# Layer tail after the expert loop: placement of the next layer's second query-weight split and the stored-row additions on the Vector engine, and the order of waits and products in the last layer's summation on the Tensor engine

A Trainium2 kernel in raw Bass, reviewed for correctness before it was run.

## The reference

~~~python
import math
import jax, jax.numpy as jnp
from jax import lax
import numpy as np
D_MODEL = 1024
BATCH = 1
SEQ = 512
DEPTH = 2
DEC_BATCH = 1
DEC_SEQ = 256
PAST_LEN = 128
HEAD_DIM = 64
N_ATT_HEADS = 8
N_KV_HEADS = 2
ATT_WIDTH = N_ATT_HEADS * HEAD_DIM
KV_WIDTH = N_KV_HEADS * HEAD_DIM
WINDOW = 128
BLOCK = 128
ROT_DIM = HEAD_DIM // 4
ROPE_THETA = 500000.0
MLSTM_WIDTH = D_MODEL - ATT_WIDTH
N_MLSTM_HEADS = 4
MLSTM_HEAD_DIM = MLSTM_WIDTH // N_MLSTM_HEADS
CHUNK = 128
CONV_WIDTH = 3
MIX_WIDTH = ATT_WIDTH + MLSTM_WIDTH
OFF_AQ = 0
OFF_AK = OFF_AQ + ATT_WIDTH
OFF_AV = OFF_AK + KV_WIDTH
OFF_MQ = OFF_AV + KV_WIDTH
OFF_MK = OFF_MQ + MLSTM_WIDTH
OFF_MV = OFF_MK + MLSTM_WIDTH
OFF_MO = OFF_MV + MLSTM_WIDTH
OFF_G = OFF_MO + MLSTM_WIDTH
N_GATE_COLS = 4 * N_MLSTM_HEADS
IN_WIDTH = OFF_G + N_GATE_COLS
N_MEM = 256
N_X_HEADS = 4
X_HEAD_DIM = D_MODEL // N_X_HEADS
N_EXPERTS = 16
N_GROUPS = 4
EXPERTS_PER_GROUP = N_EXPERTS // N_GROUPS
TOP_K = 2
D_FF_EXPERT = 512
MOE_BLOCK = 128
ALPHA = (2.0 * DEPTH) ** 0.25
BETA = (8.0 * DEPTH) ** -0.25
LN_EPS = 1e-5
RMS_EPS = 1e-6
NEG = -1e30
kernel_name = 'hymba_swa_mlstm_shared_router_moe_encoder'
def layer_norm(x, g, b):
    xf = x.astype(jnp.float32)
    mu = jnp.mean(xf, axis=-1, keepdims=True)
    var = jnp.mean(jnp.square(xf - mu), axis=-1, keepdims=True)
    y = (xf - mu) * lax.rsqrt(var + LN_EPS) * g.astype(jnp.float32) + b.astype(jnp.float32)
    return y.astype(x.dtype)
def rms_norm(x, g):
    xf = x.astype(jnp.float32)
    return xf * lax.rsqrt(jnp.mean(jnp.square(xf), axis=-1, keepdims=True) + RMS_EPS) * g.astype(jnp.float32)
def partial_rope(x, pos):
    inv_freq = ROPE_THETA ** (-jnp.arange(0, ROT_DIM, 2, dtype=jnp.float32) / ROT_DIM)
    ang = pos.astype(jnp.float32)[:, None] * inv_freq[None, :]
    cos = jnp.cos(ang)[None, :, None, :]
    sin = jnp.sin(ang)[None, :, None, :]
    xr = x[..., :ROT_DIM].astype(jnp.float32)
    x1, x2 = xr[..., :ROT_DIM // 2], xr[..., ROT_DIM // 2:]
    rot = jnp.concatenate([x1 * cos - x2 * sin, x2 * cos + x1 * sin], axis=-1).astype(x.dtype)
    return jnp.concatenate([rot, x[..., ROT_DIM:]], axis=-1)
def windowed_gqa(q, k, v, sink):
    B, S = q.shape[0], q.shape[1]
    nb = S // BLOCK
    G = N_ATT_HEADS // N_KV_HEADS
    qb = q.reshape(B, nb, BLOCK, N_KV_HEADS, G, HEAD_DIM)
    def band(t):
        tp = jnp.pad(t.reshape(B, nb, BLOCK, N_KV_HEADS, HEAD_DIM), ((0, 0), (1, 1), (0, 0), (0, 0), (0, 0)))
        return jnp.concatenate([tp[:, :-2], tp[:, 1:-1], tp[:, 2:]], axis=2)
    kw, vw = band(k), band(v)
    s = jnp.einsum('bnqhgd,bnkhd->bnhgqk', qb, kw, preferred_element_type=jnp.float32) * (1.0 / math.sqrt(HEAD_DIM))
    q_off = jnp.arange(BLOCK)[:, None]
    k_off = jnp.arange(3 * BLOCK)[None, :] - BLOCK
    in_band = jnp.abs(k_off - q_off) <= WINDOW
    k_abs = jnp.arange(nb)[:, None] * BLOCK + k_off
    in_seq = (k_abs >= 0) & (k_abs < S)
    mask = in_band[None, :, :] & in_seq[:, None, :]
    s = jnp.where(mask[None, :, None, None], s, NEG)
    sink_l = sink.astype(jnp.float32).reshape(N_KV_HEADS, G)[None, None, :, :, None, None]
    m = jnp.maximum(jnp.max(s, axis=-1, keepdims=True), sink_l)
    p = jnp.exp(s - m)
    denom = jnp.sum(p, axis=-1, keepdims=True) + jnp.exp(sink_l - m)
    o = jnp.einsum('bnhgqk,bnkhd->bnqhgd', (p / denom).astype(v.dtype), vw)
    return o.reshape(B, S, ATT_WIDTH)
def mlstm_chunkwise(q, k, v, ig, lf):
    B, H, S, D = q.shape
    nc = S // CHUNK
    qc = q.reshape(B, H, nc, CHUNK, D)
    kc = k.reshape(B, H, nc, CHUNK, D)
    vc = v.reshape(B, H, nc, CHUNK, D)
    igc = ig.reshape(B, H, nc, CHUNK)
    b = jnp.cumsum(lf.reshape(B, H, nc, CHUNK), axis=-1)
    a = b[..., -1]
    w_log = a[..., None] - b + igc
    g = jnp.max(w_log, axis=-1)
    wk = jnp.exp(w_log - g[..., None])[..., None] * kc
    c_chunk = jnp.einsum('bhnld,bhnle->bhnde', wk, vc)
    n_chunk = jnp.sum(wk, axis=-2)
    def step(carry, inp):
        C, n, m = carry
        a_c, g_c, Cc, nc_ = inp
        m_new = jnp.maximum(a_c + m, g_c)
        f_s = jnp.exp(a_c + m - m_new)
        i_s = jnp.exp(g_c - m_new)
        C_new = f_s[..., None, None] * C + i_s[..., None, None] * Cc
        n_new = f_s[..., None] * n + i_s[..., None] * nc_
        return (C_new, n_new, m_new), (C, n, m)
    init = (jnp.zeros((B, H, D, D), jnp.float32), jnp.zeros((B, H, D), jnp.float32), jnp.zeros((B, H), jnp.float32))
    xs = (jnp.moveaxis(a, 2, 0), jnp.moveaxis(g, 2, 0), jnp.moveaxis(c_chunk, 2, 0), jnp.moveaxis(n_chunk, 2, 0))
    _, (C_in, n_in, m_in) = lax.scan(step, init, xs)
    C_in = jnp.moveaxis(C_in, 0, 2)
    n_in = jnp.moveaxis(n_in, 0, 2)
    m_in = jnp.moveaxis(m_in, 0, 2)
    causal = jnp.tril(jnp.ones((CHUNK, CHUNK), dtype=bool))
    log_d = jnp.where(causal, b[..., :, None] - b[..., None, :] + igc[..., None, :], NEG)
    inter_log = b + m_in[..., None]
    m_t = jnp.maximum(inter_log, jnp.max(log_d, axis=-1))
    dmat = jnp.exp(log_d - m_t[..., None])
    inter_w = jnp.exp(inter_log - m_t)
    sw = jnp.einsum('bhnld,bhnsd->bhnls', qc, kc) * dmat
    num = jnp.einsum('bhnls,bhnsd->bhnld', sw, vc) + inter_w[..., None] * jnp.einsum('bhnld,bhnde->bhnle', qc, C_in)
    den = jnp.sum(sw, axis=-1) + inter_w * jnp.einsum('bhnld,bhnd->bhnl', qc, n_in)
    h = num / jnp.maximum(jnp.abs(den), jnp.exp(-m_t))[..., None]
    return h.reshape(B, H, S, D)
def centred_dwconv(x, w, b):
    C = x.shape[-1]
    y = lax.conv_general_dilated(x, w.reshape(CONV_WIDTH, 1, C).astype(x.dtype), window_strides=(1,),
                                 padding=[(CONV_WIDTH // 2, CONV_WIDTH // 2)],
                                 dimension_numbers=('NWC', 'WIO', 'NWC'), feature_group_count=C)
    return y + b.astype(x.dtype)
def mlstm_group(u_qk, u_v, u_o, u_gates, conv_w, conv_b, gate_bias, norm_g):
    B, S = u_qk.shape[0], u_qk.shape[1]
    qk = jax.nn.silu(centred_dwconv(u_qk, conv_w, conv_b))
    def heads(t):
        return t.reshape(B, S, N_MLSTM_HEADS, MLSTM_HEAD_DIM).transpose(0, 2, 1, 3).astype(jnp.float32)
    q = heads(qk[..., :MLSTM_WIDTH])
    k = heads(qk[..., MLSTM_WIDTH:]) * (MLSTM_HEAD_DIM ** -0.5)
    v = heads(u_v)
    gts = (u_gates + gate_bias).astype(jnp.float32).transpose(0, 2, 1)
    i_f, f_f, i_b, f_b = jnp.split(gts, 4, axis=1)
    h_f = mlstm_chunkwise(q, k, v, i_f, jax.nn.log_sigmoid(f_f))
    fl = lambda t: jnp.flip(t, axis=2)
    h_b = fl(mlstm_chunkwise(fl(q), fl(k), fl(v), fl(i_b), fl(jax.nn.log_sigmoid(f_b))))
    h = (h_f + h_b).transpose(0, 2, 1, 3)
    h = rms_norm(h, norm_g.reshape(N_MLSTM_HEADS, MLSTM_HEAD_DIM)).reshape(B, S, MLSTM_WIDTH)
    return (h * jax.nn.sigmoid(u_o.astype(jnp.float32))).astype(u_o.dtype)
def parallel_mixer(x, pos, w_in, gate_bias, conv_w, conv_b, sink, att_g, mlstm_g, w_out):
    B, S, _ = x.shape
    u = x @ w_in
    aq = partial_rope(u[..., OFF_AQ:OFF_AK].reshape(B, S, N_ATT_HEADS, HEAD_DIM), pos)
    ak = partial_rope(u[..., OFF_AK:OFF_AV].reshape(B, S, N_KV_HEADS, HEAD_DIM), pos)
    av = u[..., OFF_AV:OFF_MQ].reshape(B, S, N_KV_HEADS, HEAD_DIM)
    y_att = rms_norm(windowed_gqa(aq, ak, av, sink), att_g).astype(x.dtype)
    y_ml = mlstm_group(u[..., OFF_MQ:OFF_MV], u[..., OFF_MV:OFF_MO], u[..., OFF_MO:OFF_G], u[..., OFF_G:],
                       conv_w, conv_b, gate_bias, mlstm_g)
    return jnp.concatenate([y_att, y_ml], axis=-1) @ w_out
def memory_cross_attention(x, mem, wq, wkv, wo):
    B, S, _ = x.shape
    M = mem.shape[1]
    q = (x @ wq).reshape(B, S, N_X_HEADS, X_HEAD_DIM)
    kv = mem @ wkv
    k = kv[..., :D_MODEL].reshape(B, M, N_X_HEADS, X_HEAD_DIM)
    v = kv[..., D_MODEL:].reshape(B, M, N_X_HEADS, X_HEAD_DIM)
    s = jnp.einsum('bqhd,bkhd->bhqk', q, k, preferred_element_type=jnp.float32) * (1.0 / math.sqrt(X_HEAD_DIM))
    p = jax.nn.softmax(s, axis=-1).astype(v.dtype)
    o = jnp.einsum('bhqk,bkhd->bqhd', p, v).reshape(B, S, D_MODEL)
    return o @ wo
def route(x2, router_w, router_bias):
    T = x2.shape[0]
    s = jax.nn.sigmoid((x2 @ router_w).astype(jnp.float32))
    sel = (s + router_bias.astype(jnp.float32)).reshape(T, N_GROUPS, EXPERTS_PER_GROUP)
    grp_score = jnp.sum(lax.top_k(sel, TOP_K)[0], axis=-1)
    g_idx = jnp.argmax(grp_score, axis=-1)
    in_group = jnp.take_along_axis(sel, g_idx[:, None, None], axis=1)[:, 0]
    _, local = lax.top_k(in_group, TOP_K)
    e_idx = (g_idx[:, None] * EXPERTS_PER_GROUP + local).astype(jnp.int32)
    w = jnp.take_along_axis(s, e_idx, axis=-1)
    return e_idx, w / jnp.sum(w, axis=-1, keepdims=True)
def grouped_moe(x, router_w, router_bias, w_gate, w_up, w_down):
    B, S, D = x.shape
    T = B * S
    x2 = x.reshape(T, D)
    e_idx, gw = route(x2, router_w, router_bias)
    A = T * TOP_K
    flat_e = e_idx.reshape(A)
    flat_tok = jnp.arange(A, dtype=jnp.int32) // TOP_K
    order = jnp.argsort(flat_e)
    sorted_e = flat_e[order]
    sorted_tok = flat_tok[order]
    counts = jnp.bincount(flat_e, length=N_EXPERTS).astype(jnp.int32)
    padded = (counts + MOE_BLOCK - 1) // MOE_BLOCK * MOE_BLOCK
    pad_end = jnp.cumsum(padded)
    pad_start = pad_end - padded
    start = jnp.cumsum(counts) - counts
    dest = pad_start[sorted_e] + jnp.arange(A, dtype=jnp.int32) - start[sorted_e]
    P = A + N_EXPERTS * MOE_BLOCK
    n_blk = P // MOE_BLOCK
    slot_tok = jnp.full((P,), T, dtype=jnp.int32).at[dest].set(sorted_tok)
    xp = jnp.concatenate([x2, jnp.zeros((1, D), x2.dtype)], axis=0)[slot_tok]
    blk_e = jnp.minimum(jnp.searchsorted(pad_end, jnp.arange(n_blk, dtype=jnp.int32) * MOE_BLOCK, side='right'),
                        N_EXPERTS - 1).astype(jnp.int32)
    def expert_block(args):
        xb, e = args
        h = jax.nn.silu(xb @ w_gate[e]) * (xb @ w_up[e])
        return h @ w_down[e]
    yp = lax.map(expert_block, (xp.reshape(n_blk, MOE_BLOCK, D), blk_e)).reshape(P, D)
    y_assign = yp[dest] * gw.reshape(A)[order][:, None].astype(yp.dtype)
    y = jax.ops.segment_sum(y_assign, sorted_tok, num_segments=T)
    return y.reshape(B, S, D)
def trunk(x, mem, weights):
    (w_in, gate_bias, conv_w, conv_b, attn_sink, attn_norm_g, mlstm_norm_g, w_out, ln1_g, ln1_b,
     wq_mem, wkv_mem, wo_mem, ln2_g, ln2_b, router_w, router_bias, w_gate, w_up, w_down, ln3_g, ln3_b) = weights
    pos = jnp.arange(x.shape[1], dtype=jnp.int32)
    for l in range(DEPTH):
        y = parallel_mixer(x, pos, w_in[l], gate_bias[l], conv_w[l], conv_b[l], attn_sink[l],
                           attn_norm_g[l], mlstm_norm_g[l], w_out[l])
        x = layer_norm(ALPHA * x + y, ln1_g[l], ln1_b[l])
        y = memory_cross_attention(x, mem, wq_mem[l], wkv_mem[l], wo_mem[l])
        x = layer_norm(ALPHA * x + y, ln2_g[l], ln2_b[l])
        y = grouped_moe(x, router_w, router_bias, w_gate[l], w_up[l], w_down[l])
        x = layer_norm(ALPHA * x + y, ln3_g[l], ln3_b[l])
    return x
def setup_inputs(seed: int = 0) -> dict:
    key = jax.random.key(seed)
    ks = jax.random.split(key, 32)
    f32 = jnp.float32
    nrm = lambda k, shape, scale: jax.random.normal(k, shape, f32) * scale
    ig_b = nrm(ks[4], (DEPTH, 2, 1, N_MLSTM_HEADS), 0.1)
    fg_b = jnp.linspace(3.0, 6.0, N_MLSTM_HEADS, dtype=f32)[None, None, None, :] + nrm(ks[5], (DEPTH, 2, 1, N_MLSTM_HEADS), 0.1)
    gate_bias = jnp.concatenate([ig_b, fg_b], axis=2).reshape(DEPTH, N_GATE_COLS)
    return {
        'x_prompt': nrm(ks[0], (BATCH, SEQ, D_MODEL), 1.0),
        'x_sample': nrm(ks[1], (DEC_BATCH, DEC_SEQ, D_MODEL), 1.0),
        'mem_prompt': nrm(ks[2], (BATCH, N_MEM, D_MODEL), 1.0),
        'mem_sample': nrm(ks[3], (DEC_BATCH, N_MEM, D_MODEL), 1.0),
        'w_in': nrm(ks[6], (DEPTH, D_MODEL, IN_WIDTH), D_MODEL ** -0.5),
        'gate_bias': gate_bias,
        'conv_w': nrm(ks[7], (DEPTH, CONV_WIDTH, 2 * MLSTM_WIDTH), CONV_WIDTH ** -0.5),
        'conv_b': nrm(ks[8], (DEPTH, 2 * MLSTM_WIDTH), 0.02),
        'attn_sink': nrm(ks[9], (DEPTH, N_ATT_HEADS), 0.5),
        'attn_norm_g': 1.0 + nrm(ks[10], (DEPTH, ATT_WIDTH), 0.02),
        'mlstm_norm_g': 1.0 + nrm(ks[11], (DEPTH, MLSTM_WIDTH), 0.02),
        'w_out': nrm(ks[12], (DEPTH, MIX_WIDTH, D_MODEL), MIX_WIDTH ** -0.5 * BETA),
        'ln1_g': 1.0 + nrm(ks[13], (DEPTH, D_MODEL), 0.02),
        'ln1_b': nrm(ks[14], (DEPTH, D_MODEL), 0.02),
        'wq_mem': nrm(ks[15], (DEPTH, D_MODEL, D_MODEL), D_MODEL ** -0.5),
        'wkv_mem': nrm(ks[16], (DEPTH, D_MODEL, 2 * D_MODEL), D_MODEL ** -0.5),
        'wo_mem': nrm(ks[17], (DEPTH, D_MODEL, D_MODEL), D_MODEL ** -0.5 * BETA),
        'ln2_g': 1.0 + nrm(ks[18], (DEPTH, D_MODEL), 0.02),
        'ln2_b': nrm(ks[19], (DEPTH, D_MODEL), 0.02),
        'router_w': nrm(ks[20], (D_MODEL, N_EXPERTS), D_MODEL ** -0.5),
        'router_bias': nrm(ks[21], (N_EXPERTS,), 0.01),
        'w_gate': nrm(ks[22], (DEPTH, N_EXPERTS, D_MODEL, D_FF_EXPERT), D_MODEL ** -0.5),
        'w_up': nrm(ks[23], (DEPTH, N_EXPERTS, D_MODEL, D_FF_EXPERT), D_MODEL ** -0.5),
        'w_down': nrm(ks[24], (DEPTH, N_EXPERTS, D_FF_EXPERT, D_MODEL), D_FF_EXPERT ** -0.5 * BETA),
        'ln3_g': 1.0 + nrm(ks[25], (DEPTH, D_MODEL), 0.02),
        'ln3_b': nrm(ks[26], (DEPTH, D_MODEL), 0.02),
    }
def reference(x_prompt, x_sample, mem_prompt, mem_sample, w_in, gate_bias, conv_w, conv_b, attn_sink,
              attn_norm_g, mlstm_norm_g, w_out, ln1_g, ln1_b, wq_mem, wkv_mem, wo_mem, ln2_g, ln2_b,
              router_w, router_bias, w_gate, w_up, w_down, ln3_g, ln3_b):
    weights = (w_in, gate_bias, conv_w, conv_b, attn_sink, attn_norm_g, mlstm_norm_g, w_out, ln1_g, ln1_b,
               wq_mem, wkv_mem, wo_mem, ln2_g, ln2_b, router_w, router_bias, w_gate, w_up, w_down, ln3_g, ln3_b)
    y_prompt = trunk(x_prompt, mem_prompt, weights)
    y_sample = trunk(x_sample, mem_sample, weights)
    return (y_prompt, y_sample)
_drawn_inputs = setup_inputs
def setup_inputs(seed=0):
    import zlib
    import numpy as np
    out = dict(_drawn_inputs(seed))
    spreads = {}
    factors = {'conv_b': 5.183, 'attn_sink': 5.714, 'mlstm_norm_g': 4.483}
    for name, (base, spread) in spreads.items():
        noise = np.random.default_rng([zlib.crc32(name.encode()), seed]).standard_normal(out[name].shape)
        drawn = base * np.exp(spread * noise) if base else spread * noise
        out[name] = __import__('jax').numpy.asarray(drawn.astype(out[name].dtype))
    for name, factor in factors.items():
        out[name] = (out[name] * factor).astype(out[name].dtype)
    return out
~~~

## The kernel before

This version passed the check below.

Parts that the change does not touch are left out, as marked.

~~~python
from contextlib import ExitStack
from collections import namedtuple
import numpy as np
import concourse.bass as bass
from concourse import mybir
F32 = mybir.dt.float32
F32R = mybir.dt.float32r
I32 = mybir.dt.int32
U32 = mybir.dt.uint32
ALU = mybir.AluOpType
ACT = mybir.ActivationFunctionType
AX = mybir.AxisListType
P = 128
DEPTH = 2
D = 1024
KD = D // P
SEQS = (512, 256)
T = sum(SEQS)
NC = T // P
CHUNKS = tuple(n // P for n in SEQS)
BASE = (0, CHUNKS[0])
SEQ_OF = tuple(s for s in range(2) for _ in range(CHUNKS[s]))
HD = 64
NH = 8
NKV = 2
GRP = NH // NKV
ATT = NH * HD
MH = 4
MD = 128
ML = MH * MD
ROT = HD // 4
HALF = ROT // 2
IN_W = 2832
OFF_K, OFF_MQ, OFF_MK, OFF_MV, OFF_MO, OFF_G = 512, 768, 1280, 1792, 2304, 2816
U_Q, U_MQ, U_MK, U_MV, U_MO = range(0, 10, 2)
NG = 16
NMEM = 256
MC = NMEM // P
XH = 4
XD = D // XH
NE = 16
GROUPS = 4
EPG = NE // GROUPS
FF = 512
BLOCKS = (2 * T - NE) // P + NE
XBLOCKS = BLOCKS + 2
EXPERT_ROWS = T
EXPERT_BLOCKS = EXPERT_ROWS // P
ID_COLS = 16
ALPHA = (2.0 * DEPTH) ** 0.25
NEG = -1e30
SLOTS = 3
FAR = 1.0e6
C_ID, C_STRICT, C_ONES, C_MASK = 0, 128, 256, 384
C_TRI = 768
C_SEL = C_TRI + EPG * EPG
C_COS = C_SEL + 8 * P
C_SIN = C_COS + NC * HALF
C_FWD = C_SIN + NC * HALF
C_BWD, C_EPS_LN, C_EPS_RMS, C_ONE = C_FWD + 1, C_FWD + 2, C_FWD + 3, C_FWD + 4
C_STEP = C_FWD + 5
C_IOTA = C_STEP + NC
C_BASE = C_IOTA + XBLOCKS
C_ALL = C_BASE + NE
C_PICK = C_ALL + NC * ID_COLS
C_ROWS = C_PICK + P
M_QT, M_KT, M_KV, M_CONV = 0, 3072, 3840, 5376
M_V = M_CONV + 8 * T
M_ALL = M_V + NC * MH * (MD + 1)
SW_DIR = 1280
HALF_UNIT = 256
KVG = 272
G_HI = M_CONV + 3 * D
G_LO = G_HI + KD * KVG
X_MEM_LO, X_KM, X_MEM_HI = 0, 4096, 8192
X_X2 = X_MEM_HI + 2048
X_P, X_PT = X_X2, X_X2 + 1024
X_W3 = X_PT + 2048
LEAST = -41.4
X_STATS = (50, 58, 84)
Z_S, Z_PT = 0, GRP * 384
Z_R, Z_H = 0, 1024
Z_ALL = 3080
# ... lines 84 to 110 left out
GROUP_ORDER = [(c, n) for c in range(NC) for n in range(NKV)]
STREAM = ([("cv", 4 + j, s) for j in range(4) for s in range(2)] + [("cv", j, s) for j in range(4) for s in range(2)]
          + [(name, c, h) for name in ("v", "o") for h in range(2) for c in range(NC)])
PER_SLOT = [3, 3, 2, 3, 3, 2, 4, 4, 4, 4, 4, 4]
STARTS = [sum(PER_SLOT[:i]) for i in range(13)]
ML_GROUPS = [(h, s) for h in range(MH) for s in range(2)]
X_ITEMS = [(c, hp) for c in range(NC) for hp in range(2)]
OUT_ORDER = ([("yt", c, 1) for c in range(4)] + [("wo", 0, 0), ("wo", 0, 1)] + [("yt", c, 1) for c in (4, 5)]
             + [("wo", 0, c) for c in range(2, NC)] + [("wo", q, c) for q in range(1, 4) for c in range(NC)])
QUARTERS = [[("km", 2 * q), ("km", 2 * q + 1)] for q in range(4)] + [[("vm", q, 0), ("vm", q, 1)] for q in range(4)]
ROUTER_PARTS = ((0, 4), (4, 1), (5, 1))
ROUTER_ORDER = ([("wx", 4, 0), ("wx", 4, 1)] + [("x3", c, h) for c in range(4) for h in range(2)] + [("rl", 0), ("wx", 5, 0),
# ... lines 123 to 155 left out
NSPREAD = 3
FIRST = ([("xn", 0), ("xn", 1), ("kvg", 0), ("kvg", 1), ("xn", 2), ("q", 0), ("q", 1), ("xn", 3)]
# ... lines 158 to 160 left out
SPREAD_BANKS = ((0, 1), (2, 3), (6, 7))
LAST_SPREAD_BANKS = ((0, 1), (2, 3), (4, 7), (5, 6), (0, 1), (2, 3))
# ... lines 163 to 258 left out
TILES, USES_BEFORE_EXPERTS = [], []
# ... lines 260 to 263 left out
UNITS = ([(f"q{h}", ("q", NC - 1)) for h in range(2)] + [(f"mk{h}", ("cv", 5 + 2 * h, 1)) for h in range(2)]
# ... lines 265 to 268 left out
UNIT = {name: n for n, (name, _) in enumerate(UNITS)}
LAST_OF = {key: n for n, (name, key) in enumerate(UNITS)}
SPLITS = {name: n for n, name in enumerate(["kvg"] + [name for name, _ in UNITS] + ["wx3"])}
TURNED = {key: n for n, key in enumerate(
    [("xn", c, h) for c in range(NC) for h in range(2)] + [("yt", c, 0) for c in range(NC)] + [("yt", c, 1) for c in range(NC)]
    + [("x2", c, h) for c in (2, 3, 4, 5, 0, 1) for h in range(2)] + [("ox", cp, m) for cp in range(3) for m in range(4)])}
def build_program(nc, x_prompt, x_sample, memory, w_kvg, w_in, gate_bias, conv_w, conv_b, attn_sink,
# ... lines 276 to 278 left out
    x_rows = nc.dram_tensor("x_rows", [T, D], F32).ap()
    x_home = nc.dram_tensor("x_home", [T, D], F32).ap()
    slot_tokens = nc.dram_tensor("slot_tokens", [NE * EXPERT_ROWS, ID_COLS], F32).ap()
    slots_y = nc.dram_tensor("slots_y", [BLOCKS * P, D], F32).ap()
    with ExitStack() as ctx:
        def sb(name, cols, dt=F32):
            return ctx.enter_context(nc.sbuf_tensor(name, [P, cols], dt))
        def sem(name):
            s = ctx.enter_context(nc.semaphore(name))
# ... lines 288 to 290 left out
        banks = [ctx.enter_context(nc.psum_tensor(f"bank{i}", [P, 512], F32)) for i in range(8)]
        def sb_both(name, cols):
            with nc.sbuf_tensor(name, [P, cols], F32) as plain:
                pass
            return plain, ctx.enter_context(nc.sbuf_tensor(name + "_parts", [P, cols], F32R))
# ... lines 296 to 389 left out
        NS_ = NC * NE
# ... lines 391 to 414 left out
        slot_numbers = y_t[:, 3328:3456]
        def late(c):
            return mix[:, (c - NSPREAD) * D:(c - NSPREAD) * D + D]
        gathered = [sem(f"outputs_gathered{i}") for i in range(len(early))]
# ... lines 419 to 519 left out
        with nc.Block() as block:
            @block.sync
            def _(sp):
# ... lines 523 to 537 left out
                for l in range(DEPTH):
# ... lines 539 to 607 left out
                    if l < DEPTH - 1:
                        now[0] = l + 1
                        sp.wait_ge(moe.g_filled, n_blocks + 1)
                        load_half(sp, l + 1, "q0")
                        sp.wait_ge(moe.u_filled, n_blocks + 1)
                        load_half(sp, l + 1, "q1")
                        for c in range(NC):
                            sp.wait_ge(x_out, 6 * l + c + 1)
                            sp.dma_start(x_home[c * P:(c + 1) * P, :], x[:, c, :]).then_inc(x_kept, 16)
                            if c == 2:
                                sp.wait_ge(moe.y_filled, 2 * n_blocks + 1)
                                load_half(sp, l + 1, "mk0")
                        now[0] = l
# ... lines 621 to 626 left out
            def _(pool):
                nc.gpsimd.memset(zero_rows, 0.0).then_inc(zeros_made, 1)
                for l in range(DEPTH):
# ... lines 630 to 686 left out
                    pool.wait_ge(spread_made, 6 * l + 6)
                    pool.wait_ge(moe.y_stored, 32 * n_blocks)
                    pool.sem_inc(moe.all_stored, 1)
                    pool.wait_ge(moe.all_stored, 1)
                    for i, (c, a) in enumerate(early_rows):
# ... lines 692 to 694 left out
                        gather_outputs(early[i % len(early)], ids[:, c:c + 1], gathered[i % len(early)])
                    pool.wait_ge(moe.y_stored, 32 * n_blocks + 32)
                    pool.sem_inc(moe.all_stored, 1)
                    pool.wait_ge(moe.all_stored, 2)
# ... lines 699 to 706 left out
            def _(act):
                for l in range(DEPTH):
# ... lines 709 to 761 left out
                    if l == 0:
                        for c in range(NC + 2):
# ... lines 764 to 768 left out
                            if c == 1:
                                split("q0")
                                split("q1")
                            if c >= 2:
                                drain_q(c - 2)
# ... lines 774 to 860 left out
                    for g in range(10):
                        if g < 8:
# ... lines 863 to 871 left out
                            for sc in range(n):
                                for d in range(2):
                                    if len(pairs) >= 2 and d == 0:
                                        act.wait_ge(sw_ready, 24 * l + len(pairs) - 1)
                                    if len(pairs) >= 2 and d == 1:
                                        tile_drained(act, pairs[-2])
                                    lo, hi = (sc, n) if d == 0 else (0, sc + 1)
# ... lines 879 to 961 left out
                    for i in range(12):
# ... lines 963 to 976 left out
                        if i:
                            c, hp = X_ITEMS[i - 1]
                            key = ("px", i - 1)
                            tile_filled(act, key)
                            if (i - 1) % 4 == 0 and i > 1:
                                tile_filled(act, ("ox", (i - 1) // 4 - 1, 3))
                            nc.scalar.activation(xpt[:, 2 * hp:2 * hp + 2, :, (c % 2) * P:(c % 2 + 1) * P],
# ... lines 984 to 988 left out
                        if i == 2:
                            split("wx3")
                        if i and (i - 1) % 4 == 3:
                            cross_tail((i - 1) // 4)
                    c, hp = X_ITEMS[11]
# ... lines 994 to 1004 left out
                    for key in ROUTER_ORDER:
                        if key[0] == "wx" and key[2] == 1:
                            ln_scale(xl + key[1])
                        elif key[0] == "x3":
# ... lines 1009 to 1023 left out
                    load_ln(2, ln3_g, ln3_b)
                    if l < DEPTH - 1:
                        load_rows(l + 1)
                        now[0] = l + 1
# ... lines 1028 to 1038 left out
                    act.wait_ge(ids_ready, 1 * l + 1)
                    n_blocks = act.value_load(r_nbi[0:1, 0:1], min_val=NE, max_val=BLOCKS)
                    act.sem_inc(moe.g_ready, 1)
                    act.sem_inc(moe.yl_ready, 1)
                    act.sem_inc(moe.y_stored, 32)
                    by_block = slots_y.rearrange("(b p) d -> b p d", p=P)
                    def expert_block(b, last):
                        y_at = last_yb if last else yb
                        act.wait_ge(moe.h_done, b + 1)
                        act.wait_ge(moe.g_filled, b + 2)
# ... lines 1049 to 1056 left out
                        if last:
                            act.wait_ge(spread_turned, l + 1)
                            nc.scalar.activation(spread_t[:, :], banks[0][:, 0:NSPREAD * P], ACT.Copy).then_inc(spread_ready, 1)
                        if not last:
                            split_part(0, moe.ga_loaded, b + 2)
                        elif l < DEPTH - 1:
                            now[0] = l + 1
                            split("q0")
                            now[0] = l
                        act.wait_ge(moe.y_stored, 32 * b + 32)
                        act.wait_ge(moe.y_filled, 2 * b + 2)
                        nc.scalar.activation(y_at[:, 0:512], banks[5][:, :], ACT.Copy).then_inc(moe.yl_ready, 1)
                        act.wait_ge(moe.yl_ready, b + 2)
                        act.dma_start(by_block[b, :, 0:512], y_at[:, 0:512]).then_inc(moe.y_stored, 16)
                        if not last:
# ... lines 1072 to 1074 left out
                        else:
                            act.wait_ge(moe.y_filled, 2 * b + 3)
                            nc.scalar.activation(y_at[:, 512:D], banks[6][:, :], ACT.Copy).then_inc(moe.yr_ready, 1)
                        act.wait_ge(moe.yr_ready, b + 2)
                        act.dma_start(by_block[b, :, 512:D], y_at[:, 512:D]).then_inc(moe.y_stored, 16)
                        if last and l < DEPTH - 1:
                            now[0] = l + 1
                            split("q1")
                            now[0] = l
                    with act.Fori(0, n_blocks - 1) as b:
                        expert_block(b, False)
                    expert_block(n_blocks - 1, True)
                    act.preload_act_table_set("natural_log_exp_and_others")
                    for c in range(NC + 2):
                        if l < DEPTH - 1 and 1 <= c <= NC:
                            now[0] = l + 1
                            for h in range(2):
                                high_x(("xn", c - 1, h), c - 1, h)
                            now[0] = l
                        if c < NC:
                            ln_scale(12 + c)
                            if l == DEPTH - 1:
                                act.wait_ge(ln_gained, c + 1)
                                o = 40 + 2 * (c % 2)
                                nc.scalar.activation(x[:, c, :], x[:, c, :], ACT.Copy, scale=st[:, o + 1:o + 2]).then_inc(ln_scaled, 1)
                        if l < DEPTH - 1:
                            now[0] = l + 1
                            if c >= 2:
# ... lines 1103 to 1107 left out
            def _(dve):
                for l in range(DEPTH):
# ... lines 1110 to 1134 left out
                    def low_x2(c):
                        for h in range(2):
                            o = (c % 2) * P
                            low(("x2", c, h), x2_lo(c // 2)[:, 4 * h:4 * h + 4, o:o + P], x_hi_at(c, h))
                    def low_weights(name):
                        dve.wait_ge(w_hi, len(SPLITS) * now[0] + SPLITS[name] + 1)
                        if name == "wx3":
# ... lines 1142 to 1156 left out
                    if l == 0:
                        for c in range(NC + 2):
                            if c < NC:
                                low_x(c)
                            if c == 0:
                                low_weights("kvg")
                            if c == 1:
                                low_weights("q0")
                                low_weights("q1")
                                dve.wait_ge(rows_loaded, 4 * 16)
                            if c >= 2:
                                drain_kvg(c - 2)
                        low_weights("mk0")
                        dve.wait_ge(consts_loaded, 16)
                    else:
# ... lines 1172 to 1234 left out
                    def stream_tile(key):
# ... lines 1236 to 1260 left out
                        if i:
                            tile_finish(i - 1)
                            if STREAM[i - 1] in LAST_OF:
                                low_weights(UNITS[LAST_OF[STREAM[i - 1]] + 2][0])
                    dve.wait_ge(taps_loaded, 32 * l + 32)
                    low_weights("mk1")
                    for i in range(13):
                        w = slot_tiles(i)
# ... lines 1269 to 1315 left out
                    tile_finish(len(STREAM) - 1)
                    low_weights(UNITS[LAST_OF[STREAM[-1]] + 2][0])
                    dve.wait_ge(att_rs, 1 * l + 1)
                    for c in range(NC):
# ... lines 1320 to 1414 left out
                    for q in range(4):
                        for c in range(NC):
                            residual_quarter(q, c)
                            if q == 0 and c == 1:
                                low_y(4, 1)
                                low_y(5, 1)
                            if q == 0 and c == 4:
                                for h in range(2):
                                    dve.wait_ge(mem_hi, 2 * l + h + 1)
                                    v.tensor_tensor(memT_lo[:, 4 * h:4 * h + 4, :], mem_raw[:, 4 * h:4 * h + 4, :],
                                                    memT_hi[:, 4 * h:4 * h + 4, :].bitcast(F32), ALU.subtract).then_inc(mem_lo, 1)
                                low_weights("wo2")
                            if q in (1, 2) and c == 3:
                                low_weights(("wo3", "kv0")[q - 1])
                            if q == 3:
                                for qq in range(4):
# ... lines 1431 to 1433 left out
                                if c == 1:
                                    low_weights("kv1")
                    for q in range(8):
                        if q == 7:
                            for c in range(2, NC):
                                low_x2(c)
                        low_weights(UNITS[UNIT["kv0"] + q + 2][0])
                    for c in range(2):
                        low_x2(c)
                    for n in range(4):
                        low_weights(UNITS[UNIT["wq0"] + n + 2][0])
                    def cross_max(i):
                        o = X_STATS[i % 3]
# ... lines 1447 to 1462 left out
                    for i in range(12):
# ... lines 1464 to 1466 left out
                        if i == 1:
                            low_weights("wx2")
                        if i == 2:
                            low_weights("wx3")
                        if i % 4 == 3:
                            cp = i // 4
# ... lines 1473 to 1553 left out
                    dve.sem_inc(moe.h_done, 1)
                    dve.sem_inc(moe.yr_ready, 1)
                    residual_ln(NC + 4, 4, "wx")
                    choose(0)
# ... lines 1558 to 1634 left out
                    step(v.tensor_tensor(r_stored_ids, r_stored, sa, ALU.add))
                    for c in range(NSPREAD):
                        v.tensor_scalar(spread_rows[c], slot_numbers, r_last_slot[:, c:c + 1], gw[:, NC + c:NC + c + 1],
                                        ALU.is_equal, ALU.mult).then_inc(spread_made, 1)
                    for c in range(NSPREAD, NC):
                        v.tensor_scalar(late_scale[c], ident, gw[:, NC + c:NC + c + 1], None, ALU.mult).then_inc(spread_made, 1)
                    n_blocks = dve.value_load(r_nbi[0:1, 0:1], min_val=NE, max_val=BLOCKS)
                    if l < DEPTH - 1:
                        now[0] = l + 1
                        low_weights("kvg")
                        now[0] = l
                    def add_stored(i):
                        c, a = early_rows[i]
                        w = (gw, r_gw_stored)[a][:, c:c + 1]
                        dve.wait_ge(gathered[i % len(early)], gathers_into(l, i))
                        v.scalar_tensor_tensor(out=x[:, c, :], in0=early[i % len(early)], scalar=w, in1=x[:, c, :],
                                               op0=ALU.mult, op1=ALU.add).then_inc(combined, 1)
                        dve.wait_ge(combined, 9 * l + i + 1)
                    def expert_block(b, last):
                        dve.wait_ge(moe.g_ready, b + 2)
                        dve.wait_ge(moe.ul_filled, b + 1)
                        v.tensor_tensor(hb[:, 0:256], gact[:, 0:256], banks[3][:, 0:256], ALU.mult).then_inc(moe.hl_done, 1)
                        dve.wait_ge(moe.u_filled, b + 2)
                        v.tensor_tensor(hb[:, 256:512], gact[:, 256:512], banks[7][:, 0:256], ALU.mult).then_inc(moe.h_done, 1)
                        if not last:
                            low_block_xT(b + 1)
                            low_part(0, 4 * b + 5)
                        else:
                            now[0] = l + 1
                            if l < DEPTH - 1:
                                low_weights("q0")
                            dve.wait_ge(x_scaled, 6 * l + 6)
                            for i in range(6):
                                add_stored(i)
                            if l < DEPTH - 1:
                                low_weights("q1")
                            now[0] = l
                        if not last:
                            dve.wait_ge(moe.y_stored, 32 * b + 32)
                            dve.wait_ge(moe.y_filled, 2 * b + 3)
                            v.tensor_copy(yb[:, 512:D], banks[6][:, :]).then_inc(moe.yr_ready, 1)
                            low_part(1, 4 * b + 6)
                            low_part(2, 4 * b + 7)
                            low_part(3, 4 * b + 8)
                    with dve.Fori(0, n_blocks - 1) as b:
                        expert_block(b, False)
                    expert_block(n_blocks - 1, True)
                    dve.wait_ge(ln_rows_loaded[2], 32 * l + 32)
                    def combine(c):
                        xc = x[:, c, :]
                        if l == DEPTH - 1:
                            if c >= 2:
                                dve.wait_ge(ln_scaled, c - 1)
                            o = 40 + 2 * (c % 2)
                            stats = st[:, 70:82]
                            for h in range(2):
                                tile_filled(dve, ("sq", c, h))
                                step(v.bn_stats(stats[:, 6 * h:6 * h + 6], bank_of(("sq", c, h))[:, :]))
                            v.bn_aggr(st[:, o:o + 2], stats).then_inc(ln_var, 1)
                            own(ln_var)
                            return
                        if c < NSPREAD:
                            now[0] = l + 1
                            for h in range(2):
# ... lines 1699 to 1704 left out
                        else:
                            dve.wait_ge(gathered_late[c], l * 16 + 16)
                            step(v.scalar_tensor_tensor(out=xc, in0=late(c), scalar=gw[:, NC + c:NC + c + 1],
                                                        in1=xc, op0=ALU.mult, op1=ALU.add))
                        ln_stats(2 * NC + c, c)
# ... lines 1710 to 1715 left out
                        for h in range(2):
                            v.scalar_tensor_tensor(out=x[:, c, 512 * h:512 * h + 512], in0=bank_of(("sq", c, h))[:, :],
                                                   scalar=st[:, o:o + 1], in1=lng[:, 512 * h:512 * h + 512],
                                                   op0=ALU.subtract, op1=ALU.mult).then_inc(drain_sem(("sq", c, h)), 1)
                        tile_drained(dve, ("sq", c, 0))
                        tile_drained(dve, ("sq", c, 1))
                        dve.sem_inc(ln_gained, 1)
                    def shift(c):
                        xc, o = x[:, c, :], 40 + 2 * (c % 2)
                        dve.wait_ge(ln_rstd, 18 * l + 12 + c + 1)
                        v.scalar_tensor_tensor(out=xc, in0=xc, scalar=st[:, o + 1:o + 2], in1=lnb,
                                               op0=ALU.mult, op1=ALU.add).then_inc(x_out, 1)
                    def next_low_x(c):
                        now[0] = l + 1
                        dve.wait_ge(x_kept, 16 * c + 16)
                        low_x(c)
                        now[0] = l
                    if l < DEPTH - 1:
                        for c in range(NC):
                            combine(c)
                            if c:
                                next_low_x(c - 1)
                            step(gain(c))
                            shift(c)
                            if c < NSPREAD:
                                add_stored(6 + c)
                            if c >= 2:
                                now[0] = l + 1
                                dve.wait_ge(rows_loaded, 64 * l + 128)
                                drain_kvg(c - 2)
                                now[0] = l
                        next_low_x(NC - 1)
                        now[0] = l + 1
                        low_weights("mk0")
                        now[0] = l
                    else:
                        for c in range(NC):
                            combine(c)
                            gain_summed(c)
                            if c < NSPREAD:
                                add_stored(6 + c)
                        dve.wait_ge(ln_scaled, NC)
                        dve.wait_ge(x_out, 6 * l + NC - 1)
                        v.tensor_tensor(x[:, NC - 1, :], x[:, NC - 1, :], lnb, ALU.add).then_inc(x_out, 1)
            @block.tensor
            def _(pe):
                for l in range(DEPTH):
                    now[0] = l
                    moe = experts[l]
                    def take(key):
                        b, use = TILES[now[0]][key]
                        if use:
                            pe.wait_ge(drained[b], use)
                        return banks[b]
                    def done(ins, key):
                        ins.then_inc(filled[TILES[now[0]][key][0]], 1)
                    def unit_ready(name):
                        pe.wait_ge(w_lo, len(SPLITS) * l + SPLITS[name] + 1)
                    def spread_last(name, c):
                        pe.wait_ge(spread_ready, l)
                        for h in range(2):
                            ps = take((name, c, h))
                            done(pe.matmul(ps[:, :], spread[c], last_yb[:, 512 * h:512 * h + 512], start=True, stop=True), (name, c, h))
                    def sum_up(c):
                        pe.wait_ge(combined, 9 * l + (2 * c + 2 if c < NSPREAD else c + 4))
                        for h in range(2):
                            pe.matmul(take(("sq", c, h))[:, :], ident, x[:, c, 512 * h:512 * h + 512], start=True, stop=False)
                        if c < NSPREAD:
                            pe.wait_ge(spread_ready, l + 1)
                        else:
                            pe.wait_ge(gathered_late[c], 16 * l + 16)
                        for h in range(2):
                            pick_, rows_ = (spread[c], last_yb) if c < NSPREAD else (late_scale[c], late(c))
                            done(pe.matmul(bank_of(("sq", c, h))[:, :], pick_, rows_[:, 512 * h:512 * h + 512],
                                           start=False, stop=True), ("sq", c, h))
                    def three(ps, lhs, rhs, ks=KD):
                        for k in range(ks):
                            for a, (i, j) in enumerate(((0, 0), (0, 1), (1, 0))):
                                ins = pe.matmul(ps, lhs[i](k), rhs[j](k), start=k == 0 and a == 0, stop=k == ks - 1 and a == 2)
                        return ins
                    def by_token(c, lo):
                        return lambda k: x_hi[:, k, c * P:(c + 1) * P], lo
                    def columns(name, at=0, n=HALF_UNIT):
                        hi, lo = half_hi(name), half_lo(name)
                        return lambda k: hi[:, k, at:at + n], lambda k: lo[:, k, at:at + n]
                    def turn4(key, source):
                        ps = take(key)
                        for k in range(4):
                            ins = pe.transpose(ps[:, k * P:(k + 1) * P], source(k), ident)
                        done(ins, key)
                    def product(key, n, lhs, rhs, ks=KD):
                        ps = take(key)
                        for k in range(ks):
                            ins = pe.matmul(ps[:, 0:n], lhs(k), rhs(k), start=(k == 0), stop=(k == ks - 1))
                        done(ins, key)
                    def turn_x(c):
                        if l:
# ... lines 1813 to 1817 left out
                    def first_products(c, part):
# ... lines 1819 to 1826 left out
                        else:
# ... lines 1828 to 1830 left out
                            three(ps[:, 0:HALF_UNIT], tokens_of, columns("q0"))
                            unit_ready("q1")
                            done(three(ps[:, HALF_UNIT:512], tokens_of, columns("q1")), key)
                    if l == 0:
                        pe.wait_ge(ident_loaded, 16)
# ... lines 1836 to 2151 left out
                    pe.wait_ge(ids_ready, 1 * l + 1)
                    n_blocks = pe.value_load(r_nbi[0:1, 0:1], min_val=NE, max_val=BLOCKS)
                    pe.sem_inc(moe.g_filled, 1)
                    pe.sem_inc(moe.u_filled, 1)
                    pe.sem_inc(moe.y_filled, 1)
                    parts = [expert_part(i) for i in range(6)]
                    def expert_block(b, last):
                        pe.wait_ge(moe.xT_ready, b + 1)
                        if last:
                            pe.wait_ge(spread_made, 6 * l + 6)
                            for c in range(NSPREAD):
                                ins = pe.transpose(banks[0][:, c * P:c * P + P], spread_rows[c], ident)
                            ins.then_inc(spread_turned, 1)
                        pe.wait_ge(moe.g_ready, b + 1)
                        for h in range(2):
                            pe.wait_ge(moe.low_ready, 4 * b + 4 + h)
                            _, lo, hi = parts[h]
                            for k in range(4):
                                for a, (x_, w_) in enumerate(((xbT_hi, hi), (xbT_hi, lo), (xbT_lo, hi))):
                                    ins = pe.matmul(banks[2][:, :], x_[:, 4 * h + k, :], w_[:, k, :],
                                                    start=h == 0 and k == 0 and a == 0, stop=h == 1 and k == 3 and a == 2)
                            ins.then_inc((moe.ga_done, moe.g_filled)[h], 1)
                        pe.wait_ge(moe.h_done, b + 1)
                        for h, bank, signal in ((0, 3, moe.ul_filled), (1, 7, moe.u_filled)):
                            pe.wait_ge(moe.low_ready, 4 * b + 6 + h)
                            _, lo, hi = parts[2 + h]
                            for k in range(KD):
                                for a, (x_, w_) in enumerate(((xbT_hi, hi), (xbT_hi, lo), (xbT_lo, hi))):
                                    ins = pe.matmul(banks[bank][:, 0:256], x_[:, k, :], w_[:, k, :],
                                                    start=k == 0 and a == 0, stop=k == KD - 1 and a == 2)
                            ins.then_inc(signal, 1)
                        pe.wait_ge(moe.hl_done, b + 1)
                        for k in range(2):
                            ins = pe.transpose(banks[4][:, k * P:(k + 1) * P], hb[:, k * P:(k + 1) * P], ident)
                        ins.then_inc(moe.hTl_filled, 1)
                        if not last:
                            pe.wait_ge(moe.x_loaded, 16 * b + 16)
                            turn_block(xb)
                        pe.wait_ge(moe.h_done, b + 2)
                        for k in range(2, 4):
                            ins = pe.transpose(banks[3][:, k * P:(k + 1) * P], hb[:, k * P:(k + 1) * P], ident)
                        ins.then_inc(moe.hT_filled, 1)
                        pe.wait_ge(moe.yl_ready, b + 1)
                        pe.wait_ge(moe.yr_ready, b + 1)
                        pe.wait_ge(moe.hTl_ready, b + 1)
                        for h in range(2):
                            pe.wait_ge((moe.dl_loaded, moe.dr_loaded)[h], 16 * b + 16)
                            for k in range(4):
                                if h == 0 and k == 2:
                                    pe.wait_ge(moe.hT_ready, b + 1)
                                ins = pe.matmul(banks[5 + h][:, :], hbT[:, k, :], parts[4 + h][0][:, k, :],
                                                start=(k == 0), stop=(k == 3))
                            ins.then_inc(moe.y_filled, 1)
                    with pe.Fori(0, n_blocks - 1) as b:
                        expert_block(b, False)
                    expert_block(n_blocks - 1, True)
                    pe.wait_ge(moe.yl_ready, n_blocks + 1)
                    pe.wait_ge(moe.yr_ready, n_blocks + 1)
                    if l == DEPTH - 1:
                        for c in range(NC):
                            sum_up(c)
        with nc.Block() as end:
            @end.sync
            def _(sp):
                sp.wait_ge(out_stored, 16 * NC)
_INS = ["x_prompt", "x_sample", "memory", "w_kvg", "w_in", "gate_bias", "conv_w", "conv_b", "attn_sink",
        "attn_norm_g", "mlstm_norm_g", "w_out", "ln1_g", "ln1_b", "wq_mem", "wkv_mem", "wo_mem", "ln2_g", "ln2_b",
        "router_w", "router_bias", "w_gate", "w_up", "w_down", "ln3_g", "ln3_b"]
def by_partition(w, n):
    lead, rows, cols = w.shape[:-2], w.shape[-2], w.shape[-1]
    w = w.reshape(-1, rows // P, P, cols // n, n).transpose(0, 3, 2, 1, 4)
    return np.ascontiguousarray(w.reshape(lead + (() if cols == n else (cols // n,)) + (P, rows // P * n)))
def laid_out(inputs):
    out = dict(inputs)
    w_in = np.asarray(inputs["w_in"])
    kvg = np.concatenate([w_in[..., OFF_K:OFF_MQ], w_in[..., OFF_G:]], axis=-1)
    rest = np.concatenate([w_in[..., 0:OFF_K], w_in[..., OFF_MQ:OFF_G]], axis=-1)
    out["w_kvg"], out["w_in"] = by_partition(kvg, kvg.shape[-1]), by_partition(rest, HALF_UNIT)
    for name in ("w_out", "wq_mem", "wkv_mem", "wo_mem"):
        out[name] = by_partition(np.asarray(inputs[name]), HALF_UNIT)
    out["w_gate"] = by_partition(np.asarray(inputs["w_gate"]), FF)
    out["w_up"] = by_partition(np.asarray(inputs["w_up"]), HALF_UNIT)
    memory = np.concatenate([np.asarray(inputs["mem_prompt"])[0], np.asarray(inputs["mem_sample"])[0]])
# ... lines 2235 to 2237 left out
def kernel(**inputs):
# ... lines 2239 to 2243 left out
    for name in _INS:
        a = np.ascontiguousarray(inputs[name])
        arrays[f"in_{name}"] = a
        args.append(nc.dram_tensor(f"in_{name}", a.shape, mybir.dt.from_np(a.dtype), kind="ExternalInput").ap())
    arrays["in_consts"] = constants()
    args.append(nc.dram_tensor("in_consts", [P, C_ROWS], F32, kind="ExternalInput").ap())
    outs = [nc.dram_tensor(f"out_{i}", [1, n, D], F32, kind="ExternalOutput").ap() for i, n in enumerate(SEQS)]
# ... lines 2251 to 2254 left out
~~~

## The change

The change shortens the tail between the last expert block and the layer norm. Between layers, the low part of `q1` moves into the per-chunk loop and the last three stored-row additions move later in that loop, so the Vector engine reaches chunk 0 sooner and adds each row just before the chunk that needs it. In the last layer, the Tensor engine stops waiting for the whole of `last_yb` before summing. It starts the identity product of `x` early, and waits for each half of the last block's output only before the product that reads that half.

~~~diff
--- before.py
+++ after.py
@@ -1665,10 +1665,8 @@
                                 low_weights("q0")
                             dve.wait_ge(x_scaled, 6 * l + 6)
                             for i in range(6):
                                 add_stored(i)
-                            if l < DEPTH - 1:
-                                low_weights("q1")
                             now[0] = l
                         if not last:
                             dve.wait_ge(moe.y_stored, 32 * b + 32)
                             dve.wait_ge(moe.y_filled, 2 * b + 3)
@@ -1736,10 +1734,14 @@
                             if c:
                                 next_low_x(c - 1)
                             step(gain(c))
                             shift(c)
-                            if c < NSPREAD:
-                                add_stored(6 + c)
+                            if c == 1:
+                                now[0] = l + 1
+                                low_weights("q1")
+                                now[0] = l
+                            if c + 1 >= NSPREAD and c + 1 < NC:
+                                add_stored(c + 4)
                             if c >= 2:
                                 now[0] = l + 1
                                 dve.wait_ge(rows_loaded, 64 * l + 128)
                                 drain_kvg(c - 2)
@@ -1777,16 +1779,17 @@
                             ps = take((name, c, h))
                             done(pe.matmul(ps[:, :], spread[c], last_yb[:, 512 * h:512 * h + 512], start=True, stop=True), (name, c, h))
                     def sum_up(c):
                         pe.wait_ge(combined, 9 * l + (2 * c + 2 if c < NSPREAD else c + 4))
+                        pick_, rows_ = (spread[c], last_yb) if c < NSPREAD else (late_scale[c], late(c))
                         for h in range(2):
                             pe.matmul(take(("sq", c, h))[:, :], ident, x[:, c, 512 * h:512 * h + 512], start=True, stop=False)
-                        if c < NSPREAD:
-                            pe.wait_ge(spread_ready, l + 1)
-                        else:
-                            pe.wait_ge(gathered_late[c], 16 * l + 16)
-                        for h in range(2):
-                            pick_, rows_ = (spread[c], last_yb) if c < NSPREAD else (late_scale[c], late(c))
+                            if c < NSPREAD:
+                                pe.wait_ge(spread_ready, l + 1)
+                            else:
+                                pe.wait_ge(gathered_late[c], 16 * l + 16)
+                            if c == 0:
+                                pe.wait_ge((moe.yl_ready, moe.yr_ready)[h], n_blocks + 1)
                             done(pe.matmul(bank_of(("sq", c, h))[:, :], pick_, rows_[:, 512 * h:512 * h + 512],
                                            start=False, stop=True), ("sq", c, h))
                     def three(ps, lhs, rhs, ks=KD):
                         for k in range(ks):
@@ -2204,11 +2207,12 @@
                             ins.then_inc(moe.y_filled, 1)
                     with pe.Fori(0, n_blocks - 1) as b:
                         expert_block(b, False)
                     expert_block(n_blocks - 1, True)
-                    pe.wait_ge(moe.yl_ready, n_blocks + 1)
-                    pe.wait_ge(moe.yr_ready, n_blocks + 1)
-                    if l == DEPTH - 1:
+                    if l < DEPTH - 1:
+                        pe.wait_ge(moe.yl_ready, n_blocks + 1)
+                        pe.wait_ge(moe.yr_ready, n_blocks + 1)
+                    else:
                         for c in range(NC):
                             sum_up(c)
         with nc.Block() as end:
             @end.sync
~~~

## The check

The check is the build for the chip, then a run in the instruction-level simulator with its race detector on. The run must end, and the outputs must be finite and agree with the reference within bounds. The ways it can end:

A. it passes
B. a data race: two accesses to the same memory (SBUF, PSUM or DRAM) that nothing orders, a PSUM bank conflict among them
C. a semaphore race: a wait that different increments can meet, or an increment or clear that is not ordered with a wait and can change what the wait sees
D. deadlock or hang: instructions wait on each other for ever, whether the build finds the cycle, the simulator stops, or the run times out
E. NaN or inf turns up in an output or on the way
F. wrong values: finite, but they differ from the reference by more than the check allows
G. a read of memory that was never written or still holds another tile's data, or an access out of bounds
H. the build refuses the kernel: no space, an operand or instruction that the hardware rules do not allow, or a check of the builder such as low-precision accumulation
I. the chip stops the program with an error

## The review, before the run

**1. PSUM bank 0 at the start of `sum_up(0)`, last layer (least trust).**
- `LAST_SPREAD_BANKS` begins `(0, 1), (2, 3), (4, 7), (5, 6)`, six pairs for six chunks. On that reading `("sq", 0, 0)` is bank 0; the TILES construction is not shown.
- In the last expert block the Tensor engine transposes the spread rows into `banks[0][:, c * P:c * P + P]`. ScalarE reads them back with `nc.scalar.activation(spread_t[:, :], banks[0][:, 0:NSPREAD * P], ACT.Copy).then_inc(spread_ready, 1)`.
- Before the change, PE waited for `moe.yl_ready` at `n_blocks + 1` before any `sum_up`. ScalarE makes that increment after the spread copy in its own order, so the wait also protected bank 0.
- Now `sum_up(0)` waits only for `combined` at 9l+2 and for `take`. It then issues `pe.matmul(take(("sq", c, h))[:, :], ident, ..., start=True, stop=False)` over all 512 columns of bank 0. `spread_ready` and `yl_ready` are awaited after that write.

Other orderings looked for:
- `take` waits on `drained[0]`, but the spread copy increments `spread_ready`, not `drained[0]`.
- `hT_ready` is PE's last wait on ScalarE inside the block. The hT copies must sit in the elided lines before the spread copy, because ScalarE next waits on `y_filled`. `hT_ready` therefore precedes the copy and does not cover it.
- `combined` 9l+2 comes from `add_stored(0)` and `add_stored(1)`. They need `x_scaled` and Pool gathers gated by `spread_made` and `y_stored` 32·n_blocks, that is, stores up to the block before the last. None of these follows the spread copy.

The PE write of columns 0–511 and the ScalarE read of columns 0–383 are therefore unordered. The down products probably make the copy win in time, but time is not an order. The Trainium skill's PSUM page says a PE write beside a ScalarE read of one bank and quadrant is a collision.

**2. Other banks of `sum_up`.**
- Bank 1 held block transposes, and PE waited for `xT_ready`.
- Bank 2 (gate) is covered through `g_ready`, `h_done` and PE's wait for `h_done` b+2.
- Bank 3 is covered by `hT_ready`, bank 4 by `hTl_ready`, bank 7 by `h_done` b+2.
- Banks 5 and 6 are first taken at c=3, after the `yl_ready` and `yr_ready` waits at c=0.

**3. `last_yb` and `spread`.** The second product for h=0 follows `spread_ready` and `yl_ready`; the one for h=1 follows `yr_ready`. Both are safe. Accumulation groups lie in separate banks, so interleaving the halves does not disturb `start`/`stop`.

**4. `low_weights("q1")` at c==1.** The `w_lo` order stays kvg, q0, q1, mk0, so `unit_ready` counts still match. ScalarE's `split("q1")` does not depend on this Vector loop. In the next layer's `FIRST`, PE turns only chunks 0 and 1 before its first `q` product, and their `x_out` comes before `low_weights("q1")`, so no cycle forms.

**5. `add_stored(c + 4)` for c = 2, 3, 4.** The indices are 6, 7, 8, for chunks 3, 4, 5 by the 9l+c+4 rule in `sum_up`. Each runs before `combine(c + 1)`. All nine `combined` increments remain, in the same order. The late gathers follow the early ones on Pool, and `combine(3)` waits for a late gather. A ring of two or more buffers releases gather 8 by `add_stored(6)` at c=2; only a one-buffer ring would deadlock. The ring length is hidden, but the modulo indexing and array of semaphores suggest several.

**6. `early` storage read later.** Its address is hidden. A next-layer drain overlapping it would race unless it is ordered after the addition that reads it; the `cv` stream cannot start before `mk0`, which still comes after the loop. Modest risk.

**7. Shapes, dtypes, numerics.** Operands are unchanged. The sums keep the same terms.

Chances: A 18%, B 71%, C 2%, D 5%, E 0.5%, F 2%, G 1%, H 0.3%, I 0.2%.

Forecast: B.

## The result

The version failed with a data race.

~~~text
PsumBankConflict: PSUM bank conflict (core 0): PE WRITE(bank0) and the earlier Activation READ(bank0) both use PSUM bank 0, partitions 0-31, and nothing orders them: the earlier instruction is Activation instruction #1510 and engine PE is only synchronized with Activation instructions through #1509. Two engines may not access one 2048-byte PSUM bank within the same 32-partition quadrant at the same time, reads included and whether or not their bytes overlap (here partitions 0-127 on Activation and 0-127 on PE): the bank is one single-ported RAM per partition and the hardware does not arbitrate. On trn2 the NEFF runs to completion and NRT reports TRAINIUM_NC_ERROR_TYPE_PSUM_COLLISION (NRT_EXEC_COMPLETED_WITH_ERR, code 1004), a colliding read can return corrupted data and a colliding Activation or DVE write is mostly dropped; measured for every pairing of a PE write, an Activation read or write and a DVE read or write in one block, clean across quadrants and across banks. Order the two with a semaphore wait, or put them on different banks. (neuron-cc's scheduler fences such pairs, in a pass concourse does not run; Tile serializes the accesses to each PSUM bank.)
Prior Instruction I-4320 : ACT Activation wait:S[spread_rows_turned]>=2 out=[dt.float32@mixer_region_set+6400:[[14616, 128], [1, 384]]] in=[dt.float32@bank0_set:[[512, 128], [1, 384]], 0, 1, 0] func=ActivationFunctionType.Copy  update:S[spread_ready]++1
Current Instruction I-19964 :  PE Matmult wait:S[drained0]>=85 out=[dt.float32@bank0_set:[[512, 128], [1, 512]]] in=[dt.float32@x_set:[[6144, 128], [1, 512]], dt.float32@constants_set:[[1960, 128], [1, 128]]] start_tensor_calc=True stop_tensor_calc=False tile_size=(128, 128) tile_position=(0, 0) 
~~~

## The repair

A later version passed the same check. Against the failing version:

~~~diff
--- before.py
+++ after.py
@@ -1774,24 +1774,23 @@
                     def unit_ready(name):
                         pe.wait_ge(w_lo, len(SPLITS) * l + SPLITS[name] + 1)
                     def spread_last(name, c):
                         pe.wait_ge(spread_ready, l)
                         for h in range(2):
                             ps = take((name, c, h))
                             done(pe.matmul(ps[:, :], spread[c], last_yb[:, 512 * h:512 * h + 512], start=True, stop=True), (name, c, h))
                     def sum_up(c):
                         pe.wait_ge(combined, 9 * l + (2 * c + 2 if c < NSPREAD else c + 4))
+                        pe.wait_ge(spread_ready, l + 1)
                         pick_, rows_ = (spread[c], last_yb) if c < NSPREAD else (late_scale[c], late(c))
                         for h in range(2):
                             pe.matmul(take(("sq", c, h))[:, :], ident, x[:, c, 512 * h:512 * h + 512], start=True, stop=False)
-                            if c < NSPREAD:
-                                pe.wait_ge(spread_ready, l + 1)
-                            else:
+                            if c >= NSPREAD:
                                 pe.wait_ge(gathered_late[c], 16 * l + 16)
                             if c == 0:
                                 pe.wait_ge((moe.yl_ready, moe.yr_ready)[h], n_blocks + 1)
                             done(pe.matmul(bank_of(("sq", c, h))[:, :], pick_, rows_[:, 512 * h:512 * h + 512],
                                            start=False, stop=True), ("sq", c, h))
                     def three(ps, lhs, rhs, ks=KD):
                         for k in range(ks):
                             for a, (i, j) in enumerate(((0, 0), (0, 1), (1, 0))):
                                 ins = pe.matmul(ps, lhs[i](k), rhs[j](k), start=k == 0 and a == 0, stop=k == ks - 1 and a == 2)
~~~

## Which parts matter

Each of these was run through the same check:

- only the part of the repair at lines 1783 to 1783 (from `pick_, rows_ = (spread[c], last_yb) if c < NSPREAD else (late_scale[c]`) of the failing version: passed the check
- only the part of the repair at lines 1786 to 1788 (from `if c < NSPREAD:`) of the failing version: failed with a data race, as before

## Why

**The two accesses.** In the last expert block the Tensor engine transposes the spread rows into `banks[0][:, c * P:c * P + P]` and signals `spread_turned`. ScalarE then reads the bank back with `nc.scalar.activation(spread_t[:, :], banks[0][:, 0:NSPREAD * P], ACT.Copy).then_inc(spread_ready, 1)`. This is the tool's prior instruction: its wait is `S[spread_rows_turned]>=2`, which is `l + 1` at l = 1, its 384 columns are `NSPREAD * P`, and it updates `spread_ready`.

The current instruction is the identity product in `sum_up`. It reads `x_set` and the constants, writes 512 columns of bank 0, and has `start_tensor_calc=True stop_tensor_calc=False`. The `x` operand is printed without an offset, which fits c = 0, h = 0.

**What ordered them before.** After the expert loop PE executed `pe.wait_ge(moe.yl_ready, n_blocks + 1)` before any `sum_up`. ScalarE starts `yl_ready` at 1 and adds one per block, so the last block (b = `n_blocks - 1`) brings it to `n_blocks + 1`. That increment sits on the `y_at[:, 0:512]` copy, which ScalarE issues after the spread copy. The wait was written for `last_yb`, but it also covered bank 0.

**What the change did.** At l = `DEPTH - 1` the wait moved inside `sum_up`, under `if c == 0:`, behind the identity product. The `spread_ready` wait moved into the same place, and in the old code it also came after the identity products.

Inside `sum_up(0)` two waits remain ahead of the first write. One is `combined` at 9l + 2, which is incremented by the Vector engine's first two stored-row additions. The other is the wait of `take`, printed as `S[drained0]>=85`. The spread copy increments neither. The tool reports that PE is synchronised with ScalarE only through #1509, and the spread copy is #1510, so PE falls short by exactly that instruction.

**The repair.** `pe.wait_ge(spread_ready, l + 1)`, placed before `take`, removes the fault. The copy itself raises `spread_ready`, once per layer, so the value `l + 1` means this layer's read of bank 0 has completed. This is a real order between reader and writer. It does not merely quiet the check. The inserted line passed alone.

Dropping the inner `if c < NSPREAD` wait has nothing to do with the cure. Alone, it failed with a data race as before, because it adds no wait ahead of the identity product. Beside the inserted line it only removes a wait that is already met. The other moves of the change, `low_weights("q1")` and `add_stored(c + 4)`, are still in the version that passed, so they are not at fault.

**Not settled.** The evidence does not name #1509. It also does not show whether the two accesses overlapped in time: the tool reports missing order. The table that gives each tile its bank is left out above, but the message shows bank 0.

## On a chip

Yes, if the two overlap in time: by the Trainium skill's page "PSUM — Partial Sum Buffer", a TensorE write beside a ScalarE read of one bank and quadrant raises `PSUM_COLLISION`, the run ends with status 1004, and the colliding read mostly returns wrong data. Here that data is `spread_t`, the weighted selection matrices that add the last block's rows to the sums of the first three chunks. If the write landed wholly before the read, the copy would go wrong without a collision, because it would read the product of `x`. Whether the copy would in practice finish first is not shown.

## The review in hindsight

The forecast was right, and so was the place. The deciding step was to ask what else the moved wait had protected: "ScalarE makes that increment after the spread copy in its own order, so the wait also protected bank 0." The review then tested other paths to that copy: `take`, `hT_ready`, and `combined` with the gathers behind it. It found that none of them follows it.

The message confirms this closely, with PE synchronised through #1509 and the copy at #1510. The review's reading of bank 0 from `LAST_SPREAD_BANKS`, made without the tile table, was also borne out.

Two doubts stayed open: the length of the `early` ring for `add_stored(c + 4)`, and a later read of the `early` storage. The repaired version keeps those moves and passed. No real flaw shows.

## What to carry to other kernels

When a wait is moved later or narrowed, list everything its signalling engine had finished by that increment, and not only the buffer the wait was written for. Here a wait for an SBUF tile also kept a PSUM bank safe. Where a bank is used outside the usual take-and-drain bookkeeping, check that the next writer waits, directly or through another engine, for something that covers that bank's last read. A `start=True` product that does not need the reader's result still needs the bank, so the wait belongs before the first write and not merely before the first use of the data.
